# A change to a kernel

A Trainium2 kernel in Tile. Each change is traced through the code before it is run; then its result is given, and at the end why.

## The inputs

From the reference program:

~~~python
D_MODEL = 1024
BATCH = 1
SEQ = 512
DEPTH = 2
GRID_W = 64
CTX_LEN = 256
CONV_WIDTH = 512
CONV_K = 31
N_HEADS = 8
QK_DIM = 64
V_DIM = 2 * QK_DIM
ATTN_WIDTH = N_HEADS * V_DIM
QK_COLS = N_HEADS * 2 * QK_DIM
D_FF = 4 * D_MODEL
ROPE_BASE = 10000.0
N_FREQ_AXIS = QK_DIM // 4
Q_BLOCK = 128
EPS = 1e-6
CONV_OFF = 0
Q_OFF = CONV_OFF + 2 * CONV_WIDTH
K_OFF = Q_OFF + QK_COLS
V_OFF = K_OFF + QK_COLS
GATE_OFF = V_OFF + ATTN_WIDTH
IN_COLS = GATE_OFF + 2 * D_MODEL
kernel_name = "hybrid_conformer_diffattn_dit_block"
_drawn_inputs = setup_inputs
def setup_inputs(seed: int = 0) -> dict:
    key = jax.random.key(seed)
    ks = jax.random.split(key, 26)
    f = jnp.float32
    nrm = lambda k, shape, s: (jax.random.normal(k, shape, f) * s).astype(f)
    return {
        "x": nrm(ks[0], (BATCH, SEQ, D_MODEL), 1.0),
        "c": nrm(ks[1], (BATCH, D_MODEL), 1.0),
        "ctx": nrm(ks[2], (BATCH, CTX_LEN, D_MODEL), 1.0),
        "c_ctx": nrm(ks[3], (D_MODEL,), 1.0),
        "w_ada": nrm(ks[4], (DEPTH, D_MODEL, 6 * D_MODEL), 0.5 * D_MODEL ** -0.5),
        "b_ada": nrm(ks[5], (DEPTH, 6 * D_MODEL), 0.02),
        "norm1_g": 1.0 + nrm(ks[6], (DEPTH, D_MODEL), 0.02),
        "w_in": nrm(ks[7], (DEPTH, D_MODEL, IN_COLS), D_MODEL ** -0.5),
        "b_gate": nrm(ks[8], (DEPTH, 2 * D_MODEL), 0.02),
        "q_norm_g": 1.0 + nrm(ks[9], (DEPTH, QK_DIM), 0.02),
        "k_norm_g": 1.0 + nrm(ks[10], (DEPTH, QK_DIM), 0.02),
        "lam_q": nrm(ks[11], (DEPTH, 2, QK_DIM), 0.1),
        "lam_k": nrm(ks[12], (DEPTH, 2, QK_DIM), 0.1),
        "attn_norm_g": 1.0 + nrm(ks[13], (DEPTH, V_DIM), 0.02),
        "w_dw": nrm(ks[14], (DEPTH, CONV_K, CONV_WIDTH), CONV_K ** -0.5),
        "b_dw": nrm(ks[15], (DEPTH, CONV_WIDTH), 0.02),
        "conv_ln_g": 1.0 + nrm(ks[16], (DEPTH, CONV_WIDTH), 0.02),
        "conv_ln_b": nrm(ks[17], (DEPTH, CONV_WIDTH), 0.02),
        "w_conv_out": nrm(ks[18], (DEPTH, CONV_WIDTH, D_MODEL), CONV_WIDTH ** -0.5),
        "w_attn_out": nrm(ks[19], (DEPTH, ATTN_WIDTH, D_MODEL), ATTN_WIDTH ** -0.5),
        "w_out": nrm(ks[20], (DEPTH, D_MODEL, D_MODEL), D_MODEL ** -0.5),
        "norm2_g": 1.0 + nrm(ks[21], (DEPTH, D_MODEL), 0.02),
        "w_mlp1": nrm(ks[22], (DEPTH, D_MODEL, D_FF), D_MODEL ** -0.5),
        "w_mlp2": nrm(ks[23], (DEPTH, D_FF, D_MODEL), D_FF ** -0.5),
    }
def setup_inputs(seed=0):
    import zlib
    import numpy as np
    out = dict(_drawn_inputs(seed))
    spreads = {}
    factors = {'norm1_g': 8.0,
     'b_gate': 8.0,
     'q_norm_g': 8.0,
     'k_norm_g': 8.0,
     'lam_q': 6.775,
     'lam_k': 5.47,
     'attn_norm_g': 8.0,
     'b_dw': 8.0,
     'conv_ln_g': 8.0,
     'conv_ln_b': 8.0,
     'norm2_g': 4.277}
    for name, (base, spread) in spreads.items():
        noise = np.random.default_rng([zlib.crc32(name.encode()), seed]).standard_normal(out[name].shape)
        drawn = base * np.exp(spread * noise) if base else spread * noise
        out[name] = __import__('jax').numpy.asarray(drawn.astype(out[name].dtype))
    for name, factor in factors.items():
        out[name] = (out[name] * factor).astype(out[name].dtype)
    return out
~~~

## The kernel

This version passes the check below. Parts that the changes do not touch are left out, as marked.

~~~python
import math
from contextlib import ExitStack
import concourse.bass as bass
import concourse.tile as tile
from concourse import mybir
from concourse._compat import with_exitstack
F32 = mybir.dt.float32
F32R = mybir.dt.float32r
AF = mybir.ActivationFunctionType
ALU = mybir.AluOpType
AX = mybir.AxisListType
P = 128
D = 1024
KT = D // P
SEQ = 512
CTX = 256
NT = SEQ + CTX
NTT = NT // P
DEPTH = 2
H = 8
QK = 64
CW = 512
CT = CW // P
TAPS = 31
PAD = TAPS // 2
FF = 4096
EPS = 1e-6
Q_OFF = 2 * CW
K_OFF = Q_OFF + D
V_OFF = K_OFF + D
G_OFF = V_OFF + D
ZW = PAD + SEQ + PAD + CTX + PAD
ZC = PAD + SEQ + PAD
C_ID, C_ONE, C_SGN, C_COS, C_SIN, C_END = 0, 128, 256, 384, 640, 896
R_BADA, R_N1, R_N2, R_BG, R_BDW, R_LNG, R_LNB, R_ANG, R_C, R_CC, R_END = (
    0, 48, 56, 64, 80, 84, 88, 92, 93, 101, 109)
LAT = slice(0, SEQ)
CTXS = slice(SEQ, NT)
def f32(ap):
    return ap.bitcast(F32)
# ... lines 41 to 47 left out
):
    nc = tc.nc
    PSUM = bass.MemoryType.PSUM
    DRAM = bass.MemoryType.DRAM
    cpool = ctx.enter_context(tc.tile_pool(name="cpool", bufs=1))
    lpool = ctx.enter_context(tc.tile_pool(name="lpool", bufs=2))
    wpool = ctx.enter_context(tc.tile_pool(name="wpool", bufs=2))
    hpool = ctx.enter_context(tc.tile_pool(name="hpool", bufs=1))
    spool = ctx.enter_context(tc.tile_pool(name="spool", bufs=2))
    dpool = ctx.enter_context(tc.tile_pool(name="dpool", bufs=1, space=DRAM))
    psA = ctx.enter_context(tc.tile_pool(name="psA", bufs=2, space=PSUM))
    def mm_tile(name):
        return psA.tile([P, 512], F32, tag="mm", name=name)
    def split(hi, lo, src, lo_eng=None):
        nc.scalar.activation(out=hi, in_=src, func=AF.Copy)
        return (lo_eng or nc.vector).tensor_tensor(out=lo, in0=src, in1=f32(hi), op=ALU.subtract)
    def raw_slab(src, name):
        r = state["tp"].tile([P, KT, 256], F32, tag="raw", name=name, bufs=state["nraw"])
        nc.sync.dma_start(r, src)
        return r
    def load_slab(src, name, shape=(KT, 256), lo_eng=None):
        r = state["tp"].tile([P, *shape], F32, tag="raw", name=f"r_{name}", bufs=state["nraw"])
        if isinstance(src, (list, tuple)):
            for dst, s in src:
                nc.sync.dma_start(r[:, :, dst], s)
        else:
            state["load"] = nc.sync.dma_start(r, src)
        hi = wpool.tile([P, *shape], F32R, tag="whi", name=f"h_{name}")
        lo = wpool.tile([P, *shape], F32R, tag="wlo", name=f"l_{name}")
        half = shape[0] // 2
        engs = lo_eng if isinstance(lo_eng, tuple) else (lo_eng, lo_eng)
        with ExitStack() as behind:
            for ins in state["behind"]:
                behind.enter_context(tc.issue_after(ins))
            for n, (k, eng) in enumerate(zip((slice(0, half), slice(half, shape[0])), engs)):
                if n and state["turn"]:
                    behind.enter_context(tc.issue_after(state["turn"]))
                split(hi[:, k], lo[:, k], r[:, k], eng)
        return hi, lo
    def rows(src, col0, ncols):
        return src[:, col0 : col0 + ncols].rearrange("(k p) n -> p k n", p=P)
    def mm3(ps, st, mv, first, last):
        (sh, sl), (mh, ml) = st, mv
        nc.tensor.matmul(ps, sh, mh, start=first, stop=False)
        nc.tensor.matmul(ps, sh, ml, start=False, stop=False)
        nc.tensor.matmul(ps, sl, mh, start=False, stop=last)
    def fm_block(ps, w, m0, a, toks, nk=KT, lo_last=False):
# ... lines 95 to 106 left out
    cst = cpool.tile([P, C_COS], F32, name="cst")
# ... lines 108 to 110 left out
    fold32 = cpool.tile([P, 32], F32, name="fold32")
    nc.vector.tensor_reduce(out=fold32, in_=ident.rearrange("p (b r) -> p r b", b=4), axis=AX.X,
                            op=ALU.add)
    mhalf = cpool.tile([P, 8], F32, name="mhalf")
    nc.gpsimd.memset(mhalf, -0.5)
    xs_d = [dpool.tile([P, KT, NT], F32, name=f"xs_d{i}") for i in range(DEPTH)]
    at_d = [dpool.tile([H, P, NT], F32, name=f"at_d{i}") for i in range(DEPTH)]
    rs_d = [dpool.tile([H, SEQ if i == DEPTH - 1 else NT], F32, name=f"rs_d{i}")
            for i in range(DEPTH)]
    state = {"behind": (), "turn": None}
    both = nc.vector, nc.gpsimd
    first = {}
    def qk_slab(i, h, lo_eng=None):
        return load_slab([(slice(0, P), rows(w_in[i], Q_OFF + h * P, P)),
                          (slice(P, 256), rows(w_in[i], K_OFF + h * P, P))], f"wqk{i}_{h}",
                         lo_eng=lo_eng)
    def v_slab(i, pr, lo_eng=None):
        return load_slab(rows(w_in[i], V_OFF + 256 * pr, 256), f"wv{i}_{pr}", lo_eng=lo_eng)
    def layer_params(i):
        L = {}
        mi = state["mi"]
        sm = state["tp"].tile([P, 512], F32, tag="t2k", bufs=state["nt"], name=f"sm{i}")
        sm = sm[:, : 2 * P].rearrange("p (a b) -> p a b", a=2)
        nc.sync.dma_start(sm, small[i])
        ps = mi(f"smps{i}")
        for j in range(2):
            nc.tensor.transpose(ps[:, j * P : j * P + P], sm[:, j], ident)
        both = lpool.tile([P, 2, P], F32, tag="cols", name=f"cols{i}")
        nc.vector.tensor_copy(both.rearrange("p a b -> p (a b)"), ps[:, : 2 * P])
        cols = L["cols"] = both[:, 0]
        L["wdc"] = both[:, 1]
        tmp = state["tp"].tile([P, 512], F32, tag="t2k", bufs=state["nt"], name=f"lp{i}")
        gr = lpool.tile([P, 2, QK], F32, tag="gr", name=f"gr{i}", bufs=1)
        nc.sync.dma_start(gr[:, 0, :], q_norm_g[i].partition_broadcast(P))
        nc.sync.dma_start(gr[:, 1, :], k_norm_g[i].partition_broadcast(P))
        nc.vector.tensor_scalar(gr[:, 1, :], gr[:, 1, :], 8.0, None, ALU.mult)
        cs = state["tp"].tile([P, 512], F32, tag="t2k", bufs=state["nt"], name=f"cs{i}")
        nc.sync.dma_start(cs, consts[:, C_COS:C_END])
        cosT = cs[:, :256].rearrange("p (t d) -> p t d", t=4)
        sinT = cs[:, 256:].rearrange("p (t d) -> p t d", t=4)
        tC = lpool.tile([P, 4, 2, QK], F32, tag="tC", name=f"tC{i}", bufs=1)
        tS = lpool.tile([P, 4, 2, QK], F32, tag="tS", name=f"tS{i}", bufs=1)
        hq = QK // 2
        for s in range(2):
            nc.vector.tensor_tensor(
                out=tC[:, :, s, :], in0=cosT,
                in1=gr[:, s, :].unsqueeze(1).to_broadcast([P, 4, QK]), op=ALU.mult)
            for a, b in ((0, hq), (hq, 0)):
                nc.vector.tensor_tensor(
                    out=tS[:, :, s, a : a + hq], in0=sinT[:, :, a : a + hq],
                    in1=gr[:, s, b : b + hq].unsqueeze(1).to_broadcast([P, 4, hq]),
                    op=ALU.mult)
        L["gr"], L["tC"], L["tS"] = gr, tC, tS
        lam_init = 0.8 - 0.6 * math.exp(-0.3 * i)
        lq, lk = tmp[0:2, 2 * QK : 3 * QK], tmp[0:2, 3 * QK : 4 * QK]
        nc.sync.dma_start(lq, lam_q[i])
        nc.sync.dma_start(lk, lam_k[i])
        nc.vector.tensor_tensor(out=lq, in0=lq, in1=lk, op=ALU.mult)
        ls = tmp[0:2, 4 * QK : 4 * QK + 1]
        nc.vector.tensor_reduce(out=ls, in_=lq, axis=AX.X, op=ALU.add)
        nc.scalar.activation(out=ls, in_=ls, func=AF.Exp)
        ps = mi(f"lamps{i}")
        nc.tensor.matmul(ps[:, 0:1], cst[0:2, C_SGN : C_SGN + P], ls, start=True, stop=True)
        nlam = lpool.tile([P, 1], F32, tag="nlam", name=f"nlam{i}")
        nc.vector.tensor_scalar(nlam, ps[:, 0:1], -lam_init, None, ALU.add)
        L["nlam"] = nlam
        ag = lpool.tile([P, 1], F32, tag="ag", name=f"ag{i}")
        nc.vector.tensor_scalar(ag, cols[:, R_ANG : R_ANG + 1], 1.0 - lam_init, None, ALU.mult)
        L["ag"] = ag
        L["ad"] = lpool.tile([P, 2, 48], F32, tag="ad", name=f"ad{i}")
        L["A1"] = lpool.tile([P, 2, KT], F32, tag="A1", name=f"A1{i}")
        L["A2"] = lpool.tile([P, 2, KT], F32, tag="A2", name=f"A2{i}")
        return L
    def ada_slab(i, L, s):
        mi = state["mi"]
        r = raw_slab(rows(w_ada[i], 256 * s, 256), f"ada{i}_{s}")
        ps = mi(f"adaps{i}_{s}")
        for k in range(KT):
            j = k % 4
            nc.tensor.matmul(ps[32 * j : 32 * j + 32, :256], cvec[:, k, :], r[:, k, :],
                             start=k < 4, stop=k >= 4, tile_position=(0, 32 * j))
        if state["nt"] == 3:
            sb = state["tp"].tile([P, 512], F32, tag="t2k", bufs=3, name=f"adasb{i}_{s}")[:, :256]
        else:
            sb = spool.tile([P, 512], F32, tag="dg", name=f"adasb{i}_{s}", bufs=1)[:, :256]
        nc.scalar.activation(out=sb, in_=ps[:, :256], func=AF.Copy)
        pc = ps[:, 256:512]
        for m in range(2):
            nc.tensor.transpose(pc[:, m * P : m * P + P], sb[:, m * P : m * P + P], ident)
        ad = L["ad"][:, :, 2 * s : 2 * s + 2]
        for q in range(2):
            nc.vector.tensor_reduce(
                out=ad[:, q], in_=pc.rearrange("p (m j r) -> p m j r", m=2, j=4)[:, :, :, q],
                axis=AX.X, op=ALU.add)
        nc.vector.tensor_tensor(
            out=ad, in0=ad,
            in1=L["cols"][:, R_BADA + 2 * s : R_BADA + 2 * s + 2].unsqueeze(1)
            .to_broadcast([P, 2, 2]),
            op=ALU.add)
    def ada_rows(i, L):
        def fold(s0):
            ps = state["mi"](f"adaps{i}_{s0}")
            for c_ in range(4):
                nc.tensor.matmul(ps[32 * c_ : 32 * c_ + 32, :32], fold32, part[:, c_],
                                 start=True, stop=True, tile_position=(0, 32 * c_))
            nc.vector.tensor_tensor(
                out=L["ad"][:, :, 2 * s0 : 2 * s0 + 16].rearrange("p q (n m) -> p n q m", n=8),
                in0=ps[:, :32].rearrange("p (n q m) -> p n q m", n=8, q=2),
                in1=L["cols"][:, R_BADA + 2 * s0 : R_BADA + 2 * s0 + 16]
                .rearrange("p (n m) -> p n m", n=8).unsqueeze(2).to_broadcast([P, 8, 2, 2]),
                op=ALU.add)
        def load(n):
            r = state["rp"].tile([P, KT // 2, 256], F32, tag="araw", bufs=1, name=f"ar{i}_{n}")
            nc.sync.dma_start(r, rows(w_ada[i], 256 * (n // 2), 256)[:, 4 * (n % 2) : 4 * (n % 2) + 4])
            return r
        r = load(0)
        for n in range(48):
            s = n // 2
            if n % 2 == 0:
                a = state["tp"].tile([P, 512], F32, tag="t2k", bufs=state["nt"], name=f"adaac{i}_{s}")
                a = a.rearrange("p (q n) -> p q n", q=2)
            for j in range(4):
                k = 4 * (n % 2) + j
                for q in range(2):
                    if k == 0:
                        nc.scalar.activation(out=a[:, q], in_=r[:, j], func=AF.Copy,
                                             scale=cvec[:, k, q : q + 1])
                    else:
                        nc.vector.scalar_tensor_tensor(
                            out=a[:, q], in0=r[:, j], scalar=cvec[:, k, q : q + 1], in1=a[:, q],
                            op0=ALU.mult, op1=ALU.add)
            if n < 47:
                r = load(n + 1)
            yield
            if n % 2:
                if s % 8 == 0:
                    part = spool.tile([P, 4, P], F32, tag="dg", bufs=1, name=f"adp{i}_{s}")[:, :, :32]
                b = state["tp"].tile([P, 512], F32, tag="t2k", bufs=state["nt"], name=f"adat{i}_{s}")
                nc.vector.transpose(out=b, in_=a.rearrange("p q n -> p (q n)"))
                nc.vector.tensor_reduce(
                    out=part[:, :, 4 * (s % 8) : 4 * (s % 8) + 4].rearrange("p c n -> p n c"),
                    in_=b.rearrange("p (n c r) -> p n c r", n=4, c=4), axis=AX.X, op=ALU.add)
                if s % 8 == 7:
                    fold(s - 7)
    def ada_gain(L, which, ks=slice(0, KT)):
        par, r0, nm = ((1, R_N1, "A1"), (4, R_N2, "A2"))[which]
        for s in range(2):
            nc.vector.scalar_tensor_tensor(
                out=L[nm][:, s, ks], in0=L["ad"][:, s, par * KT + ks.start : par * KT + ks.stop],
                scalar=1.0, in1=L["cols"][:, r0 + ks.start : r0 + ks.stop],
                op0=ALU.add, op1=ALU.mult)
    def rstd_bcast(colsum, n, scale, name):
        ms = spool.tile([P, 8], F32, tag="ms", name=f"ms_{name}")
        nc.vector.tensor_scalar(ms[:, :n], colsum, scale, EPS, ALU.mult, ALU.add)
        nc.gpsimd.tensor_tensor(out=ms[:, :n], in0=ms[:, :n], in1=mhalf[:, :n], op=ALU.pow)
        dg = spool.tile([P, 4, P], F32, tag="dg", name=f"dg_{name}", bufs=1)
        for t in range(n):
            nc.vector.tensor_scalar(dg[:, t, :], ident, ms[:, t : t + 1], None, ALU.mult)
        return dg
    def bcast(ps, dg, n):
        nc.tensor.matmul(ps[:, : n * P], ones, dg[:, :n, :].rearrange("p t d -> p (t d)"),
                         start=True, stop=True)
    def norm_mod(xt, acc, toks, s, A, sh, hh, hl, name):
        mi = state["mi"]
        n = (toks.stop - toks.start) // P
        W = n * P
        ps = mi(f"nc_{name}")
        for t in range(n):
            lo = toks.start + t * P
            nc.tensor.matmul(ps[:, t : t + 1], acc[:, lo : lo + P], ones[:, 0:1],
                             start=True, stop=True)
        dg = rstd_bcast(ps[:, :n], n, 1.0 / D, name)
        rb = mi(f"nb_{name}")
        bcast(rb, dg, n)
        for k in range(KT):
            u = state["xp"].tile([P, 512], F32, tag="u", bufs=3, name=f"nu_{name}_{k}")
            nc.vector.scalar_tensor_tensor(
                out=u[:, :W], in0=xt[:, k, toks], scalar=A[:, s, k : k + 1], in1=rb[:, :W],
                op0=ALU.mult, op1=ALU.mult)
            o = u[:, :W] if k % 2 else hh[:, k, toks]
            nc.scalar.activation(out=o, in_=u[:, :W], func=AF.Identity, bias=sh[:, s, k : k + 1])
            if k % 2:
                low = split(hh[:, k, toks], hl[:, k, toks], u[:, :W], nc.gpsimd)
            else:
                nc.vector.scalar_tensor_tensor(
                    out=hl[:, k, toks], in0=u[:, :W], scalar=sh[:, s, k : k + 1],
                    in1=f32(hh[:, k, toks]), op0=ALU.add, op1=ALU.subtract)
        return low.ins
    def sumsq(acc, xt, k, toks, name):
        if k == 0:
            nc.scalar.activation(out=acc[:, toks], in_=xt[:, k, toks], func=AF.Square)
        else:
            sq = state["xp"].tile([P, 512], F32, tag="u", bufs=3, name=f"nsq_{name}_{k}")
            W = toks.stop - toks.start
            nc.scalar.activation(out=sq[:, :W], in_=xt[:, k, toks], func=AF.Square)
            nc.vector.tensor_tensor(out=acc[:, toks], in0=acc[:, toks], in1=sq[:, :W], op=ALU.add)
    xpool = tc.tile_pool(name="xpool0", bufs=1, side="right", reuse_waits="tile")
    xp = xpool.__enter__()
    mpool = tc.tile_pool(name="mi0", bufs=2, space=PSUM)
    mp = mpool.__enter__()
    state["mi"] = lambda name: mp.tile([P, 512], F32, tag="mi", name=name)
    state["tp"], state["nraw"], state["nt"] = xp, 4, 3
    XN = xp.tile([P, KT, NT], F32, tag="XN", name="XN0")
    X = xp.tile([P, KT, NT], F32, tag="X", name="X0")
    stp_ = tc.tile_pool(name="stage", bufs=4, reuse_waits="tile")
    stp = stp_.__enter__()
    xns = [stp.tile([P, D], F32, tag="xn", name=f"xn{t}", bufs=2) for t in range(NTT)]
    xrs = []
    for t in range(NTT):
        xr = stp.tile([P, D], F32, tag="xr", name=f"xr{t}", bufs=4)
# ... lines 321 to 323 left out
        if t == 1:
            L = layer_params(0)
    w_qk = qk_slab(0, 0, nc.gpsimd)
    def flip(dst, src, t, name):
        for h in range(2):
            ps = mm_tile(f"{name}_{h}")
            for k in range(4):
                nc.tensor.transpose(ps[:, k * P : k * P + P],
                                    src[:, (4 * h + k) * P : (4 * h + k + 1) * P], ident)
            o = dst[:, 4 * h : 4 * h + 4, t * P : t * P + P]
            i_ = ps.rearrange("p (k d) -> p k d", k=4)
            if h == 0:
                nc.scalar.activation(out=o, in_=i_, func=AF.Copy)
            else:
                nc.vector.tensor_copy(o, i_)
    rs = xp.tile([P, 8], F32, name="rs")
# ... lines 340 to 348 left out
    cvec = cpool.tile([P, KT, 32], F32, name="cvec")
    nc.gpsimd.memset(cvec, 0.0)
    sg = xp.tile([P, 16], F32, name="sg")
# ... lines 352 to 356 left out
    hh = hpool.tile([P, KT, NT], F32R, tag="hh", name="h1h_0")
    hl = hpool.tile([P, KT, NT], F32R, tag="hl", name="h1l_0")
    ps_qk = [mm_tile(f"qk0_0_{t}") if t < 2 else
             mp.tile([P, 512], F32, tag="q0", name=f"qk0_0_{t}", bufs=4) for t in range(NTT)]
    def qk_part(k):
        for t in range(NTT):
            ts = slice(t * P, t * P + P)
            mm3(ps_qk[t][:, :256], (hh[:, k, ts], hl[:, k, ts]),
                (w_qk[0][:, k, :], w_qk[1][:, k, :]), k == 0, k == KT - 1)
# ... lines 366 to 388 left out
    def turn_tile(name):
        return mp.tile([P, 512], F32, tag="q0", name=name, bufs=4)
    for i in range(DEPTH):
        last = i == DEPTH - 1
        groups = [LAT] if last else [LAT, CTXS]
# ... lines 394 to 396 left out
        cols = L["cols"]
        wi = w_in[i]
        qpool = tc.tile_pool(name=f"qpool{i}", bufs=2, side="right", reuse_waits="tile")
        qp = qpool.__enter__()
        apool = tc.tile_pool(name=f"apool{i}", bufs=2, reuse_waits="tile")
        ap = apool.__enter__()
        state["tp"], state["nraw"] = ap, 1
        def tp_tile(name):
            return pX.tile([P, 512], F32, tag="tp", name=name)
        def hst(k, t):
            s = slice(t * P, t * P + P)
            return hh[:, k, s], hl[:, k, s]
        zt = [None] * CT
        Z = None
        conv_w = {}
        CONV_NEXT = {("a", 0): ("a", 1), ("a", 1): ("g", 0), ("g", 0): ("g", 1)}
        def conv_load(part, s):
            return load_slab(rows(wi, (CW if part == "g" else 0) + 256 * s, 256), f"wc{part}{i}_{s}")
        def conv_a(s):
            nonlocal Z
            if Z is None:
                Z = qp.tile([P, CT, ZC if last else ZW], F32, tag="qk", name=f"z{i}")
# ... lines 419 to 421 left out
            for m in range(2):
                cc = 2 * s + m
                z = zt[cc] = Z[:, cc]
                for g in groups:
                    W = g.stop - g.start
# ... lines 427 to 433 left out
        def conv_g(s):
            w = conv_w.pop(("g", s), None) or conv_load("g", s)
            for m in range(2):
                cc = 2 * s + m
                for g in groups:
                    W = g.stop - g.start
# ... lines 440 to 442 left out
                    sgt = ap.tile([P, 768], F32, tag="e0", name=f"sg{i}_{cc}_{g.start}", bufs=2)
# ... lines 444 to 450 left out
        def gate_slab(half, s, lo_eng=None):
            wg[half, s] = load_slab(rows(wi, G_OFF + half * D + 256 * s, 256),
                                    f"wg{i}_{half}_{s}", lo_eng=lo_eng)
        def conv_g1_ahead():
            g = conv_g(1)
            yield next(g)
            gate_slab(1, 0, nc.gpsimd)
            yield from g
            gate_slab(1, 1)
        sqs = [ap.tile([P, 4, QK + 1], F32, tag=f"sqe{n}", name=f"sqe{i}_{n}", bufs=1) for n in range(2)]
# ... lines 461 to 465 left out
        def qk_head(h):
            pre = first.pop("ps") if h == 0 else []
            w = first.pop("w") if h == 0 else qk_slab(i, h, both)
            QA = qp.tile([P, 4 * NT + 2 * nv], F32R, tag="qk", name=f"qk{i}_{h}")
            QH = QA[:, : 4 * NT].rearrange("p (g d) -> p g d", g=4)
            QL = QA[:, 4 * NT :].rearrange("p (g d) -> p g d", g=2)
            R = ap.tile([P, NTT, 4], F32, tag="rqk", name=f"rqk{i}_{h}")
            QKt[h] = QH, QL
            def project(t):
# ... lines 475 to 478 left out
                rw = ap.tile([P, 4, QK], F32, tag="rw", name=f"rw{i}_{h}_{t}", bufs=4)
# ... lines 480 to 488 left out
                d = ap.tile([P, 4, 2, QK], F32, tag="dup", name=f"dup{i}_{h}_{t}", bufs=3)
                if t < 4:
                    a = ap.tile([P, 4, QK], F32, tag="sc", name=f"ra{i}_{h}_{t}", bufs=4)
                    b = ap.tile([P, 4, QK], F32, tag="sc", name=f"rb{i}_{h}_{t}", bufs=4)
# ... lines 493 to 525 left out
            def ctx_keys():
                ps = mm_tile(f"kc{i}_{h}")
                fm_block(ps[:, :CTX], w, P, lambda k: (hh[:, k], hl[:, k]), CTXS)
                kc = ap.tile([P, 4, QK], F32, tag="sc", name=f"kc{i}_{h}", bufs=4)
                kc = kc.rearrange("p g d -> p (g d)")
                nc.scalar.activation(out=kc, in_=ps[:, :CTX], func=AF.Copy)
                return kc
            def ctx_norm(kc):
# ... lines 534 to 536 left out
                rw = ap.tile([P, 4, QK], F32, tag="rw", name=f"rwc{i}_{h}", bufs=4)
# ... lines 538 to 546 left out
                d = ap.tile([P, 4, 2, QK], F32, tag="dup", name=f"dupc{i}_{h}", bufs=3)
# ... lines 548 to 552 left out
            def ctx_turn(d):
                tp = mm_tile(f"kcD{i}_{h}")
                for g in range(4):
                    nc.tensor.transpose(tp[:, g * P : g * P + P],
                                        d[:, g].rearrange("p a d -> p (a d)"), ident)
                tpv = tp.rearrange("p (j m d) -> p m j d", j=2, m=2)
                o = QH[:, 2:4, CTXS].rearrange("p m (j d) -> p m j d", j=2)
                nc.scalar.activation(out=o, in_=tpv, func=AF.Copy)
                nc.vector.tensor_tensor(out=o[QK:], in0=tpv[QK:], in1=f32(o[QK:]),
                                        op=ALU.subtract)
# ... lines 563 to 582 left out
        def with_late(gen):
            old, late[:] = list(late), []
            for c_ in gen:
                yield c_
                if old:
                    old.pop(0)()
                    yield 0.5
            for f_ in old:
                f_()
                yield 0.5
        def v_pair(pr):
            w = first.pop("v") if pr == 0 and "v" in first else v_slab(i, pr, both)
            vh, vl = (ap.tile([P, NTT, 256], F32R, tag=tg, name=f"{tg}{i}_{pr}")
# ... lines 596 to 605 left out
        def attend(h):
            QH, QL = QKt[h]
            vh, vl = Vt[h]
            U = {}
            def scores(t):
# ... lines 611 to 614 left out
                if j == 0:
                    ng = 2 if lat else 1
                    U[u] = dict(
                        nk=nk, kb=kb, gw=nk // ng,
                        wT=[[ap.tile([P, 3, 256], F32R, tag=tg, name=f"{tg}{i}_{h}_{u}_{g}",
                                     bufs=3) for tg in ("wth", "wtl")] for g in range(ng)],
                        es2=ap.tile([P, 2], F32, tag="es2", name=f"es2{i}_{h}_{u}"))
# ... lines 622 to 624 left out
                st = ap.tile([P, 8], F32, tag="st", name=f"st{nm}", bufs=4)
                for m in range(2):
                    S = pS.tile([P, 768], F32, tag="S", name=f"S{nm}_{m}")
# ... lines 628 to 638 left out
                    e = ap.tile([P, 768], F32, tag=f"e{m}", name=f"e{m}{nm}", bufs=2 - m)
# ... lines 640 to 653 left out
            def turn(t):
                u, j = t // 2, t % 2
                wt, gw = W.pop(t), U[u]["gw"]
                js = slice(j * P, j * P + P)
                for g, (th, tl) in enumerate(U[u]["wT"]):
                    tp = tp_tile(f"wT{i}_{h}_{t}_{g}")
                    for q in range(gw):
                        kk = g * gw + q
                        nc.tensor.transpose(tp[:, q * P : q * P + P],
                                            wt[:, kk * P : kk * P + P], ident)
                    split(th[:, :gw, js], tl[:, :gw, js],
                          tp[:, : gw * P].rearrange("p (q d) -> p q d", q=gw))
            def values(u):
                d = U[u]
                nk, kb, gw = d["nk"], d["kb"], d["gw"]
                av = pX.tile([P, 512], F32, tag="av", name=f"av{i}_{h}_{u}")
# ... lines 670 to 674 left out
                sq = ap.tile([P, 256], F32, tag="osq", name=f"osq{i}_{h}_{u}", bufs=1)
                nc.scalar.activation(out=sq, in_=av[:, :256], func=AF.Square)
                uo = ap.tile([P, 256], F32, tag="uo", name=f"uo{i}_{h}_{u}")
# ... lines 678 to 680 left out
            def finish(u):
                d = U.pop(u)
                pc = d["av"][:, 256:258]
                for j in range(2):
                    nc.tensor.matmul(pc[:, j : j + 1], d["sq"][:, j * P : j * P + P],
                                     ones[:, 0:1], start=True, stop=True)
                r = rsall[:, h * qt_n + 2 * u : h * qt_n + 2 * u + 2]
                for j in range(2):
                    nc.scalar.activation(out=r[:, j : j + 1], in_=pc[:, j : j + 1],
                                         func=AF.Identity, scale=1.0 / P,
                                         bias=d["es2"][:, j : j + 1])
                nc.gpsimd.tensor_tensor(out=r, in0=r, in1=mhalf[:, :2], op=ALU.pow)
            alone = h == H - 1
            W = {}
# ... lines 695 to 712 left out
        rsall = spool.tile([P, H * qt_n], F32, tag="rsall", name=f"rsall{i}", bufs=1)
        def spill_rstd():
            n = H * qt_n
            ps = mm_tile(f"rsT{i}")
            nc.tensor.transpose(ps[:n, :P], rsall, ident)
            row = spool.tile([P, 4, P], F32, tag="dg", name=f"rst{i}", bufs=1)[:, 0]
            nc.vector.tensor_copy(row[:n], ps[:n, :P])
            nc.sync.dma_start(rs_d[i].rearrange("h (t p) -> (h t) p", p=P), row[:n])
            yield 0.5
        def drain(gen):
            for _ in gen:
                pass
        def chain_(*gens):
            for g in gens:
                yield from g
        def with_carry(gen):
            old, carry[:] = list(carry), []
            for n, cst_ in enumerate(gen):
                yield cst_
                for _ in range(2):
                    if old:
                        c_, f_, a_ = old.pop(0)
                        f_(a_)
                        yield c_
            for c_, f_, a_ in old:
                f_(a_)
                yield c_
        def rest_of(steps):
            for c_, f_, a_ in steps:
                f_(a_)
                yield c_ + 2.0
        def merge(main, fill, ratio):
            due = 0.0
            for cst_ in main:
                due += cst_ * ratio
                while fill is not None and due > 0:
                    try:
                        due -= next(fill)
                    except StopIteration:
                        fill = None
            if fill is not None:
                drain(fill)
        def part(gen, n):
            for _ in range(n):
                c_ = next(gen, None)
                if c_ is None:
                    return
                yield c_
# ... lines 761 to 785 left out
        pspool = tc.tile_pool(name=f"psS{i}", bufs=2, space=PSUM, reuse_waits="tile")
        pS = pspool.__enter__()
        psx = tc.tile_pool(name=f"psX{i}", bufs=1, space=PSUM, reuse_waits="tile")
# ... lines 789 to 818 left out
        gpool = tc.tile_pool(name=f"gpool{i}", bufs=1, reuse_waits="tile")
        gp = gpool.__enter__()
        state["tp"], state["nraw"], state["nt"] = gp, 2, 4
        mcp = tc.tile_pool(name=f"psC{i}", bufs=2, space=PSUM, reuse_waits="tile")
        mc = mcp.__enter__()
        mip = tc.tile_pool(name=f"psM{i}", bufs=4, space=PSUM, reuse_waits="tile")
        mi_ = mip.__enter__()
        state["mi"] = lambda name: mi_.tile([P, 512], F32, tag="mi", name=name)
        def ps_for(g, name):
            if g.start:
                return mc.tile([P, 512], F32, tag="mc", name=name)
            return mm_tile(name)
        def g3(name, dt=F32):
            return gp.tile([P, NT], dt, tag="g3", name=name, bufs=16)
        wdc = L["wdc"]
        CV = nv if last else SEQ + PAD + CTX
        CA = qp.tile([P, CT, CV], F32, tag="qk", name=f"cacc{i}")
# ... lines 836 to 851 left out
        def some_taps(n):
            for _ in range(n):
                next(tap, None)
        branch = [(h, g) for g in groups for h in range(0, H, 512 // (g.stop - g.start))]
        ready = []
        def branch_load(h, g):
            W = g.stop - g.start
            per = 512 // W
            r = gp.tile([P, 512], F32, tag="t2k", bufs=4,
                        name=f"ar{i}_{h}_{g.start}").rearrange("p (h d) -> p h d", h=per)
            nc.sync.dma_start(r, at_d[i][h : h + per, :, g].rearrange("h p d -> p h d"))
            rb = gp.tile([P, 512], F32, tag="ar", bufs=3, name=f"arb{i}_{h}_{g.start}")
# ... lines 864 to 870 left out
        for half, lst in ((1, ga), (0, gc)):
            for s in range(4):
# ... lines 873 to 878 left out
                for m in range(2):
# ... lines 880 to 882 left out
                    for g in groups:
                        W = g.stop - g.start
# ... lines 885 to 893 left out
        CH = qp.tile([P, CT, nv], F32R, tag="qk", name=f"ch{i}")
        normed = []
        def layer_norm():
            bank, vs = {}, {}
            for a0, W, t0 in cgr:
                mu = bank[t0] = state["mi"](f"ln{i}_{t0}")
                tot = gp.tile([P, 512], F32, tag="ar", bufs=3, name=f"tot{i}_{t0}")[:, :W]
# ... lines 901 to 905 left out
                v = vs[t0] = gp.tile([P, 512], F32, tag="t2k", bufs=4, name=f"vs{i}_{t0}")
                for cc in range(CT):
# ... lines 908 to 912 left out
                    else:
                        sq = gp.tile([P, 512], F32, tag="ar", bufs=3, name=f"csq{i}_{t0}_{cc}")
# ... lines 915 to 926 left out
            for a0, W, t0 in cgr:
                rb = bank[t0]
                bcast(rb, dg[t0], W // P)
                for cc in range(CT):
# ... lines 931 to 935 left out
                    sgt = gp.tile([P, 512], F32, tag="ar", bufs=3, name=f"cs{i}_{t0}_{cc}")
# ... lines 937 to 943 left out
        while branch:
            if not ready:
                branch_load(*branch[0])
            (h, g), r = branch.pop(0), ready.pop(0)
            split(ah[:, h : h + r.shape[1], g], al[:, h : h + r.shape[1], g], r)
        for s in range(4):
            w = load_slab(rows(w_attn_out[i], 256 * s, 256), f"wao{i}_{s}")
            if not state.get("ada_done"):
                ada_slab(i, L, 16 + s)
            for g in groups:
                W = g.stop - g.start
                for m in range(2):
                    mb = 2 * s + m
                    ps = ps_for(g, f"ya{i}_{mb}_{g.start}")
                    fm_block(ps[:, :W], w, m * P, lambda k: (ah[:, k], al[:, k]), g)
                    nc.vector.tensor_tensor(out=ga[mb][:, g], in0=ga[mb][:, g], in1=ps[:, :W],
                                            op=ALU.mult)
                    if last and (s, m) == (3, 0):
                        next(ln, None)
                if s < 1 + last:
                    some_taps(per_ya)
# ... lines 965 to 967 left out
            if s >= last:
                next(ln, None)
        CL = hpool.tile([P, KT, NT], F32R, tag="hl", name=f"cl{i}")
        for cc in range(CT):
# ... lines 972 to 977 left out
        for s in range(2):
# ... lines 979 to 982 left out
            if not state.get("ada_done"):
                ada_slab(i, L, 20 + 2 * s)
                ada_slab(i, L, 21 + 2 * s)
            for m in range(4):
                mb = 4 * s + m
                for g in groups:
                    W = g.stop - g.start
                    ps = ps_for(g, f"yc{i}_{mb}_{g.start}")
                    fm_block(ps[:, :W], w, m * P, lambda k: (CH[:, k], CL[:, k]), g, nk=CT,
                             lo_last=True)
                    nc.vector.tensor_tensor(out=gc[mb][:, g], in0=gc[mb][:, g], in1=ps[:, :W],
                                            op=ALU.mult)
                rr = {}
                for g in groups:
                    rr[g.start] = gp.tile([P, 512], F32, tag="ar", bufs=3,
# ... lines 998 to 1001 left out
                ml[mb] = g3(f"ml{i}_{mb}", F32R)
                for g in groups:
                    split(mh[mb][:, g], ml[mb][:, g], rr[g.start])
        qpool.__exit__(None, None, None)
        if not state.get("ada_done"):
            ada_gain(L, 1)
        gate1 = L["ad"][:, :, 2 * KT : 3 * KT]
        sh2 = L["ad"][:, :, 3 * KT : 4 * KT]
        gate2 = L["ad"][:, :, 5 * KT : 6 * KT]
        xpool = tc.tile_pool(name=f"xpool{i + 1}", bufs=1, side="right", reuse_waits="tile")
        xp = xpool.__enter__()
        X = xp.tile([P, KT, NT], F32, tag="X", name=f"X{i + 1}")
        acc = xp.tile([P, NT], F32, tag="acc", name=f"acc{i}_2")
        state["xp"] = xp
        for k in range(KT):
            nc.sync.dma_start(X[:, k, :nv], xs_d[i][:, k, :nv])
        def residual(mb, g, ps, gate):
            W = g.stop - g.start
            s = int(g.start >= SEQ)
            state["done"] = nc.vector.scalar_tensor_tensor(
                out=X[:, mb, g], in0=ps[:, :W], scalar=gate[:, s, mb : mb + 1], in1=X[:, mb, g],
                op0=ALU.mult, op1=ALU.add).ins
        def out_block(w, s, g, m, hidden, gate, nm, stats):
            mb = 2 * s + m
            W = g.stop - g.start
            ps = ps_for(g, f"{nm}_{mb}_{g.start}")
            fm_block(ps[:, :W], w, m * P, hidden, g)
            residual(mb, g, ps, gate)
            if stats:
                sumsq(acc, X, mb, g, f"s{nm}_{g.start}")
        def out_slabs(load, hidden, gate, nm, norm=None, after=None, ahead=(), tick=None):
            for s in range(2 if norm else 4):
                w = load(s)
                for g in halves if norm else groups:
                    for m in range(2):
                        out_block(w, s, g, m, hidden, gate, nm, norm)
                        if tick and g is LAT:
                            tick()
                if after:
                    after(s)
            if norm:
                ws = {s: load(s) for s in (2, 3)}
                for g in halves:
                    for s in (2, 3):
                        for m in range(2):
                            out_block(ws[s], s, g, m, hidden, gate, nm, norm)
                        if g is halves[-1]:
                            if s - 2 < len(ahead):
                                ahead[s - 2]()
                    norm(g)
                if after:
                    after(2)
                    after(3)
        h2h = hpool.tile([P, KT, NT], F32R, tag="hh", name=f"h2h{i}")
        h2l = hpool.tile([P, KT, NT], F32R, tag="hl", name=f"h2l{i}")
        def norm2(g):
            norm_mod(X, acc, g, int(g.start >= SEQ), L["A2"], sh2, h2h, h2l, f"n2_{i}_{g.start}")
        w1 = {}
        def mlp1_slab(cch, s):
            w1[cch, s] = load_slab(rows(w_mlp1[i], 1024 * cch + 256 * s, 256),
                                   f"w1_{i}_{cch}_{s}", lo_eng=None if last else nc.gpsimd)
        out_slabs(lambda s: load_slab(rows(w_out[i], 256 * s, 256), f"wo{i}_{s}"),
                  lambda k: (mh[k], ml[k]), gate1, f"o{i}", norm2, None,
                  (lambda: mlp1_slab(0, 0), lambda: mlp1_slab(0, 1)))
        if not last:
            Ln = layer_params(i + 1)
            acc = xp.tile([P, NT], F32, tag="acc", name=f"acc{i}_3")
            rpool = tc.tile_pool(name="araw", bufs=1, reuse_waits="tile")
            state["rp"] = rpool.__enter__()
            ada_todo = ada_rows(i + 1, Ln)
            hh = hpool.tile([P, KT, NT], F32R, tag="hh", name=f"h1h_{i + 1}")
            hl = hpool.tile([P, KT, NT], F32R, tag="hl", name=f"h1l_{i + 1}")
        def ada_step():
            if not last:
                with tc.issue_after(state["done"]):
                    next(ada_todo, None)
        for cch in range(4):
            fh, fl = [None] * KT, [None] * KT
            def hidden(w, mb, m, g):
                W = g.stop - g.start
                ps = ps_for(g, f"f{i}_{cch}_{mb}_{g.start}")
                fm_block(ps[:, :W], w, m * P, lambda k: (h2h[:, k], h2l[:, k]), g)
                r = gp.tile([P, 512], F32, tag="ar", bufs=3, name=f"fr{i}_{cch}_{mb}_{g.start}")
                nc.scalar.activation(out=r[:, :W], in_=ps[:, :W], func=AF.Relu)
                nc.scalar.activation(out=fh[mb][:, g], in_=r[:, :W], func=AF.Square)
                nc.scalar.activation(out=r[:, :W], in_=r[:, :W], func=AF.Square)
                state["done"] = nc.vector.tensor_tensor(
                    out=fl[mb][:, g], in0=r[:, :W], in1=f32(fh[mb][:, g]), op=ALU.subtract).ins
            for mb in range(KT):
                fh[mb] = g3(f"fh{i}_{cch}_{mb}", F32R)
                fl[mb] = g3(f"fl{i}_{cch}_{mb}", F32R)
            for s0 in ((0, 2), (2, 3), (3, 4)) if cch == 0 else ((n, n + 1) for n in range(4)):
                for s in range(*s0):
                    if (cch, s) not in w1:
                        mlp1_slab(cch, s)
                ws = {s: w1.pop((cch, s)) for s in range(*s0)}
                for g in halves if cch == 0 and s0[0] == 0 else groups:
                    for s in range(*s0):
                        for m in range(2):
                            hidden(ws[s], 2 * s + m, m, g)
                            if g is LAT and (s, m) != (3, 1):
                                ada_step()
            fin = cch == 3
            if fin and not last:
                drain(ada_todo)
                ada_gain(Ln, 0)
            def norm1(g):
                if g is CTXS:
                    qk_start()
                state["n1"] = norm_mod(X, acc, g, int(g.start >= SEQ), Ln["A1"],
                                       Ln["ad"][:, :, 0:KT], hh, hl, f"n1_{i + 1}_{g.start}")
            def v_first():
                state["turn"] = state["n1"]
                first["v"] = v_slab(i + 1, 0, nc.gpsimd)
                state["turn"] = None
            def qk_start():
                w = first["w"]
                ps = first["ps"] = [(mm_tile if t < 2 else state["mi"])(f"qk{i + 1}_0_{t}")
                                    for t in range(4)]
                for k in range(KT):
                    for t in range(4):
                        ts = slice(t * P, t * P + P)
                        mm3(ps[t][:, :256], (hh[:, k, ts], hl[:, k, ts]),
                            (w[0][:, k, :], w[1][:, k, :]), k == 0, k == KT - 1)
            def after(s):
                if fin and not last:
                    nc.sync.dma_start(xs_d[i + 1][:, 2 * s : 2 * s + 2, :],
                                      X[:, 2 * s : 2 * s + 2, :])
                if fin and last:
                    for t in range(4):
                        ps = state["mi"](f"oT{s}_{t}")
                        for m in range(2):
                            nc.tensor.transpose(ps[:, m * P : m * P + P],
                                                X[:, 2 * s + m, t * P : t * P + P], ident)
                        ot = gp.tile([P, 512], F32, tag="t2k", bufs=4, name=f"ot{s}_{t}")
                        if t % 2:
                            nc.scalar.activation(out=ot[:, :256], in_=ps[:, :256], func=AF.Copy)
                        else:
                            nc.vector.tensor_copy(ot[:, :256], ps[:, :256])
                        nc.sync.dma_start(out[0, t * P : t * P + P, 256 * s : 256 * s + 256],
                                          ot[:, :256])
            out_slabs(
# ... lines 1144 to 1150 left out
        if not last:
# ... lines 1152 to 1154 left out
            L = Ln
# ... lines 1156 to 1160 left out
_INS = ['x', 'c', 'ctx', 'c_ctx', 'w_ada', 'b_ada', 'norm1_g', 'w_in', 'b_gate', 'q_norm_g',
        'k_norm_g', 'lam_q', 'lam_k', 'attn_norm_g', 'w_dw', 'b_dw', 'conv_ln_g', 'conv_ln_b',
        'w_conv_out', 'w_attn_out', 'w_out', 'norm2_g', 'w_mlp1', 'w_mlp2']
_OUTS = [((1, SEQ, D), 'float32')]
# ... lines 1165 to 1184 left out
def _small(g):
    import numpy as np
    a = np.zeros((DEPTH, P, 2, P), np.float32)
    for i in range(DEPTH):
        for r, v in ((R_BADA, g["b_ada"][i]), (R_N1, g["norm1_g"][i]), (R_N2, g["norm2_g"][i]),
                     (R_BG, g["b_gate"][i]), (R_BDW, g["b_dw"][i]), (R_LNG, g["conv_ln_g"][i]),
                     (R_LNB, g["conv_ln_b"][i]), (R_ANG, g["attn_norm_g"][i]),
                     (R_C, g["c"][0]), (R_CC, g["c_ctx"])):
            rows = v.reshape(-1, P)
            a[i, r : r + len(rows), 0] = rows
        a[i, : TAPS * CT, 1] = g["w_dw"][i].reshape(TAPS * CT, P)
    return a
def kernel(**inputs):
# ... lines 1198 to 1207 left out
    for name, a in given.items():
        arrays[f"in_{name}_dram"] = a
        args.append(nc.dram_tensor(f"in_{name}_dram", a.shape, _mybir.dt.from_np(a.dtype), kind="ExternalInput").ap())
    for i, (shape, dtype) in enumerate(_OUTS):
        dt = _mybir.dt.from_np(_np.dtype(dtype))
        args.append(nc.dram_tensor(f"out_{i}_dram", shape, dt, kind="ExternalOutput").ap())
# ... lines 1214 to 1219 left out
~~~

## The check

Each version is built for the chip and then run in the instruction-level simulator with its race detector on. The run must end, and the outputs must be finite and agree with the reference within bounds. A version can fail by a data race, a semaphore race, a deadlock, NaN or inf, wrong values, a read of memory that it has not written, or a refusal by the build. The simulator fills memory that was never written with NaN and refuses most reads of bytes that still belong to an earlier tile. Tile gives a tile its slot at its first write; tiles of one tag take their slots in the order in which the code first writes them, while other ready work may be reordered; a deadlock over slots is found when the kernel is built.

## Change 1, to the kernel above

~~~diff
--- before.py
+++ after.py
@@ -207,30 +207,34 @@
             in1=L["cols"][:, R_BADA + 2 * s : R_BADA + 2 * s + 2].unsqueeze(1)
             .to_broadcast([P, 2, 2]),
             op=ALU.add)
-    def ada_rows(i, L):
-        def fold(s0):
+    def ada_rows(groups):
+        steps = [(i, s0, ns, n) for i, s0, ns in groups for n in range(2 * ns)]
+        def fold(i, L, s0, ns, part):
             ps = state["mi"](f"adaps{i}_{s0}")
             for c_ in range(4):
-                nc.tensor.matmul(ps[32 * c_ : 32 * c_ + 32, :32], fold32, part[:, c_],
+                nc.tensor.matmul(ps[32 * c_ : 32 * c_ + 32, : 4 * ns], fold32, part[:, c_],
                                  start=True, stop=True, tile_position=(0, 32 * c_))
             nc.vector.tensor_tensor(
-                out=L["ad"][:, :, 2 * s0 : 2 * s0 + 16].rearrange("p q (n m) -> p n q m", n=8),
-                in0=ps[:, :32].rearrange("p (n q m) -> p n q m", n=8, q=2),
-                in1=L["cols"][:, R_BADA + 2 * s0 : R_BADA + 2 * s0 + 16]
-                .rearrange("p (n m) -> p n m", n=8).unsqueeze(2).to_broadcast([P, 8, 2, 2]),
+                out=L["ad"][:, :, 2 * s0 : 2 * (s0 + ns)].rearrange("p q (n m) -> p n q m", n=ns),
+                in0=ps[:, : 4 * ns].rearrange("p (n q m) -> p n q m", n=ns, q=2),
+                in1=L["cols"][:, R_BADA + 2 * s0 : R_BADA + 2 * (s0 + ns)]
+                .rearrange("p (n m) -> p n m", n=ns).unsqueeze(2).to_broadcast([P, ns, 2, 2]),
                 op=ALU.add)
-        def load(n):
-            r = state["rp"].tile([P, KT // 2, 256], F32, tag="araw", bufs=1, name=f"ar{i}_{n}")
-            nc.sync.dma_start(r, rows(w_ada[i], 256 * (n // 2), 256)[:, 4 * (n % 2) : 4 * (n % 2) + 4])
+        def load(step):
+            i, s0, _, n = step
+            r = state["rp"].tile([P, KT // 2, 256], F32, tag="araw", bufs=1, name=f"ar{i}_{s0}_{n}")
+            nc.sync.dma_start(
+                r, rows(w_ada[i], 256 * (s0 + n // 2), 256)[:, 4 * (n % 2) : 4 * (n % 2) + 4])
             return r
-        r = load(0)
-        for n in range(48):
-            s = n // 2
-            if n % 2 == 0:
-                a = state["tp"].tile([P, 512], F32, tag="t2k", bufs=state["nt"], name=f"adaac{i}_{s}")
+        r = load(steps[0])
+        for at, (i, s0, ns, n) in enumerate(steps):
+            L, s, h = state["mod"][i], n // 2, n % 2
+            if h == 0:
+                a = state["tp"].tile([P, 512], F32, tag="t2k", bufs=state["nt"],
+                                     name=f"adaac{i}_{s0 + s}")
                 a = a.rearrange("p (q n) -> p q n", q=2)
             for j in range(4):
-                k = 4 * (n % 2) + j
+                k = 4 * h + j
                 for q in range(2):
                     if k == 0:
                         nc.scalar.activation(out=a[:, q], in_=r[:, j], func=AF.Copy,
@@ -239,19 +243,20 @@
                         nc.vector.scalar_tensor_tensor(
                             out=a[:, q], in0=r[:, j], scalar=cvec[:, k, q : q + 1], in1=a[:, q],
                             op0=ALU.mult, op1=ALU.add)
-            if n < 47:
-                r = load(n + 1)
+            if at + 1 < len(steps):
+                r = load(steps[at + 1])
             yield
-            if n % 2:
-                if s % 8 == 0:
-                    part = spool.tile([P, 4, P], F32, tag="dg", bufs=1, name=f"adp{i}_{s}")[:, :, :32]
-                b = state["tp"].tile([P, 512], F32, tag="t2k", bufs=state["nt"], name=f"adat{i}_{s}")
+            if h:
+                if s == 0:
+                    part = spool.tile([P, 4, 4 * ns], F32, tag=f"adp{ns}", bufs=1, name=f"adp{i}_{s0}")
+                b = state["tp"].tile([P, 512], F32, tag="t2k", bufs=state["nt"],
+                                     name=f"adat{i}_{s0 + s}")
                 nc.vector.transpose(out=b, in_=a.rearrange("p q n -> p (q n)"))
                 nc.vector.tensor_reduce(
-                    out=part[:, :, 4 * (s % 8) : 4 * (s % 8) + 4].rearrange("p c n -> p n c"),
+                    out=part[:, :, 4 * s : 4 * s + 4].rearrange("p c n -> p n c"),
                     in_=b.rearrange("p (n c r) -> p n c r", n=4, c=4), axis=AX.X, op=ALU.add)
-                if s % 8 == 7:
-                    fold(s - 7)
+                if s == ns - 1:
+                    fold(i, L, s0, ns, part)
     def ada_gain(L, which, ks=slice(0, KT)):
         par, r0, nm = ((1, R_N1, "A1"), (4, R_N2, "A2"))[which]
         for s in range(2):
@@ -980,9 +985,6 @@
             w = load_slab(w_conv_out[i][:, 512 * s : 512 * s + 512]
                           .rearrange("(k p) n -> p k n", p=P), f"wco{i}_{s}", shape=(CT, 512))
             state["behind"] = ()
-            if not state.get("ada_done"):
-                ada_slab(i, L, 20 + 2 * s)
-                ada_slab(i, L, 21 + 2 * s)
             for m in range(4):
                 mb = 4 * s + m
                 for g in groups:
@@ -1035,7 +1037,7 @@
                 for g in halves if norm else groups:
                     for m in range(2):
                         out_block(w, s, g, m, hidden, gate, nm, norm)
-                        if tick and g is LAT:
+                        if tick and (g is LAT or norm and m):
                             tick()
                 if after:
                     after(s)
@@ -1056,25 +1058,28 @@
         h2l = hpool.tile([P, KT, NT], F32R, tag="hl", name=f"h2l{i}")
         def norm2(g):
             norm_mod(X, acc, g, int(g.start >= SEQ), L["A2"], sh2, h2h, h2l, f"n2_{i}_{g.start}")
+        if not last:
+            rpool = tc.tile_pool(name="araw", bufs=1, reuse_waits="tile")
+            state["rp"] = rpool.__enter__()
+            state["mod"] = {i: L}
+            ada_todo = ada_rows([(i, 20, 4)] + [(i + 1, 4 * n, 4) for n in range(6)])
+        def ada_step():
+            if not last:
+                with tc.issue_after(state["done"]):
+                    next(ada_todo, None)
         w1 = {}
         def mlp1_slab(cch, s):
             w1[cch, s] = load_slab(rows(w_mlp1[i], 1024 * cch + 256 * s, 256),
                                    f"w1_{i}_{cch}_{s}", lo_eng=None if last else nc.gpsimd)
         out_slabs(lambda s: load_slab(rows(w_out[i], 256 * s, 256), f"wo{i}_{s}"),
                   lambda k: (mh[k], ml[k]), gate1, f"o{i}", norm2, None,
-                  (lambda: mlp1_slab(0, 0), lambda: mlp1_slab(0, 1)))
+                  (lambda: mlp1_slab(0, 0), lambda: mlp1_slab(0, 1)), tick=ada_step)
         if not last:
             Ln = layer_params(i + 1)
             acc = xp.tile([P, NT], F32, tag="acc", name=f"acc{i}_3")
-            rpool = tc.tile_pool(name="araw", bufs=1, reuse_waits="tile")
-            state["rp"] = rpool.__enter__()
-            ada_todo = ada_rows(i + 1, Ln)
+            state["mod"][i + 1] = Ln
             hh = hpool.tile([P, KT, NT], F32R, tag="hh", name=f"h1h_{i + 1}")
             hl = hpool.tile([P, KT, NT], F32R, tag="hl", name=f"h1l_{i + 1}")
-        def ada_step():
-            if not last:
-                with tc.issue_after(state["done"]):
-                    next(ada_todo, None)
         for cch in range(4):
             fh, fl = [None] * KT, [None] * KT
             def hidden(w, mb, m, g):
@@ -1099,7 +1104,7 @@
                     for s in range(*s0):
                         for m in range(2):
                             hidden(ws[s], 2 * s + m, m, g)
-                            if g is LAT and (s, m) != (3, 1):
+                            if g is LAT and (s, m) != (3, 1) or g is not groups[0] and (s, m, s0[0]) == (1, 1, 0):
                                 ada_step()
             fin = cch == 3
             if fin and not last:
~~~

### Trace

1. Hunks in order.
 - `ada_rows(groups)`: a flat `steps` list; `fold` takes `i, L, s0, ns, part`. `part` moves from spool tag "dg" to a new tag `f"adp{ns}"` of shape [P, 4, 4*ns]. `L` is looked up in `state["mod"]`. Tags t2k, araw and mi are still used.
 - conv-out: `ada_slab(i, L, 20 + 2*s)` and `21 + 2*s` are removed (ad columns 40..47, mi banks, "dg").
 - `out_slabs`: the tick condition widens to `g is LAT or norm and m`.
 - The araw pool, `state["rp"]`, `state["mod"]`, `ada_todo` and `ada_step` move ahead of the w_out pass, which now gets `tick=ada_step`.
 - After `layer_params(i + 1)`: `state["mod"][i + 1] = Ln`.
 - The MLP tick gains one extra case.

2. Who writes the columns that the removed slabs wrote? Slab s writes `L["ad"][:, :, 2*s : 2*s+2]`, so slabs 20..23 wrote columns 40..47. That is exactly `gate2 = L["ad"][:, :, 5*KT : 6*KT]`. Group `(i, 20, 4)` writes `2*s0 : 2*(s0+ns)` = 40:48, the same range. `ada_gain(L, 1)` reads 32..39 and `sh2` is 24..31; slabs 16..19 are still called in the attention-out loop. Nothing that the w_out pass reads came from the removed calls.

3. Does the layer-0 fold precede the first gate2 read in program order? Call k of `next` runs iteration k-1, after the tail behind the previous yield. `fold` for steps 0..7 sits behind the eighth yield, so it runs in call 9.
 `halves` is defined in omitted lines; `if g is CTXS` in `norm1` shows that CTXS is in it for layer 0. With [LAT, CTXS], each s in 0, 1 gives LAT m=0, m=1 and CTXS m=1, so 3, and 6 in all. With LAT cut in two plus CTXS it is also 1+1+1 per s, so 6.
 MLP chunk 0 with s0=(0,2) then adds 4 LAT ticks plus one for CTXS in the first case. In the second it adds one per half, then 2 and 1 from the later pieces, so at least 11 in all. Call 9 therefore comes before chunk 0's second-matmul pass, where gate2 is first needed. Tile tracks the write-then-read, and this is closed.

4. Does iteration 8 look up `state["mod"][1]` before it exists? It runs in call 9, while the w_out pass makes only 6 calls and its second phase has no tick. `state["mod"][i + 1] = Ln` follows that pass. `load(steps[8])`, run inside iteration 7, uses only `w_ada[i]`. The key is present.

5. Names and closures. Inside the generator `i` is a local loop variable, and the fold runs before the loop rebinds it. At step 7, `fold(0, L, 20, 4, part)` gets layer 0's L. `load` unpacks its own `i`. `state["done"]` is set by `residual` inside `out_block`, before the first tick. For the last layer `ada_step` does nothing, so the unbound-in-that-iteration pool is not touched.

6. Shapes and indices. Step (0, 20, 4, n) loads columns `256*(20 + n//2)`, K half n%2: n=0 gives 5120, n=7 gives slab 23 at 5888, ending at 6144. Layer-1 groups start at 0, 4, ..., 20, so all 24 slabs are covered. Steps total 7*8=56.
 `part[:, :, 4*s : 4*s+4]` for s=0..3 fills all 16 columns before the fold reads `part[:, c_]`, so nothing unwritten is read. The four matmuls write `ps[32*c_ : +32, :16]`, one quadrant each with start=True; the PSUM page says the bits clear per bank and quadrant, so they do not disturb each other. The add reads `ps[:, :16]` as n=4, q=2, m=2 against bias columns 40..47, and the shapes [P,4,2,2] agree. It has one PSUM input and one SBUF input, which is legal on VectorE.

7. Is `part` safe while norm2 runs? It is live from call 3 (the tail of step 1) to call 9, and norm2's `rstd_bcast` needs spool "dg" with bufs=1 in between. Had `part` stayed in "dg", norm2's tile would wait on a fold that comes later in the code. The new tag "adp4" separates them. The next group's `part` is first written after the previous fold in code order, so one slot suffices.

8. t2k across `layer_params`: are 4 slots enough? After call 6, iterations 4 and 5 have filled accumulator a2; its transpose is behind that yield. `layer_params(1)` then takes sm, cs and tmp, so with a2 all four slots may be held when b2's turn comes in call 7. b2's writer reads a2, so a2's slot cannot free first.
 Must b2 take a2's slot? Tile allocates from a pool of free slots, and sm, cs and tmp end with readers that precede b2: the PE transposes for sm, the tC/tS products for cs, the lamps matmul for tmp. None depends on b2 or a2. sm, tmp and cs in turn need three slots beside a2, and b0, a1, b1 have had their last readers by call 5. There is no cycle. A strict rotation of slots would collide at distance 4, but that is not how slots are described.

9. araw with bufs=1: `load(steps[at + 1])` is written after all reads of the current r, so each DMA waits on earlier instructions only. It may be scheduled on the SP queue ahead of later w_out, w1 and parameter loads and may then delay them. What it waits for is the ACT and VectorE products of the step, which need only r, cvec and a t2k slot, and a `state["done"]` already emitted. The edges all point backwards.

10. Do added VectorE steps break the w_out pass? They write a, b, part and later ad, none of which X, acc, h2h or h2l share. Both SBUF inputs of `scalar_tensor_tensor` start at partition 0, so the quadrant warning does not apply. `fold` takes a mi bank briefly; norm2 has finished emitting its mi use before call 9.

11. Completion and space. Calls by the end: `drain(ada_todo)` at `fin` finishes anything left, before `ada_gain(Ln, 0)`; extra calls return None. The tick that the omitted second-matmul call passes is not visible, but the drain covers any count. The araw pool is the same 4 KiB, opened earlier with no other pool opened or closed between, so the nesting is unchanged. Growth is 4*16*4 = 256 bytes in spool; the total cannot be formed.

12. Weighing: no certain fault was met. The riskiest new access is the gate2 read now fed by the deferred fold, closed by the call count in step 3, where `fold` in call 9 precedes chunk 0's `residual`. Next is t2k occupancy in step 8, closed by allocation from free slots. A deadlock there, or lack of space for 256 bytes, is the remaining doubt. The forecast is that this version passes.

Verdict before the run: it passes the check (chance of passing: 84 in 100).

### Result

The version passed the check.

## Why change 1 passed

A near version read memory that it had not written, or went out of bounds:

~~~text
RuntimeError: Attempt to read data for sbuf tensor ad0_141 (id: 28) accessed memory that's uninitialized
~~~

From that version to this one:

~~~diff
--- before.py
+++ after.py
@@ -1038,5 +1038,5 @@
                     for m in range(2):
                         out_block(w, s, g, m, hidden, gate, nm, norm)
-                        if tick and g is LAT:
+                        if tick and (g is LAT or norm and m):
                             tick()
                 if after:
~~~

The risky place is gate2 of the first layer. The change removes `ada_slab(i, L, 20 + 2 * s)` and `ada_slab(i, L, 21 + 2 * s)`, so columns 40 to 47 of `L["ad"]` are now written only by the `fold` of group `(i, 20, 4)`. That fold sits behind the eighth `yield`, so it runs in the ninth `next`; `residual` of the first MLP chunk reads `gate2` afterwards.

`if tick and (g is LAT or norm and m):` keeps this right. Suppose `halves` holds two pieces of the latent range plus CTXS (its definition is left out). The w_out pass then ticks three times for each s in 0, 1, so six; chunk 0 adds three, two and one. Call 9 falls inside its first piece.

The near version has only `if tick and g is LAT`. No latent piece is then LAT, the w_out pass ticks zero times, and chunk 0 leaves the total at six, short of nine. Its message names `ad0_141`, uninitialized; the reader is likely `scalar=gate[:, s, mb : mb + 1]`. Had `halves` held LAT whole, the near version would have counted 4 + 8 = 12 and met the fold in time, so its failure supports the split.

The rule, that memory must be written before it is read, comes from the check, and the message shows it.

On a chip. No chip run of this version is shown, and a pass in the simulator leaves that open.

The trace in hindsight. Step 3 decided it, counting calls against the ninth `next`. Recounted for a latent range cut in two: 6 + 3 + 2 + 1 = 12, so "at least 11" holds; with LAT whole it is 6 + 8 = 14. Step 3 rested on the left-out definition of `halves` and covered both cases; step 11 left the tick of the omitted `out_slabs` call open, rightly. Step 8 rested on slots coming from a free pool, and the pass settles that doubt: the build found no deadlock over t2k. The pass also settles the doubt about 256 more bytes of spool. Step 7's account of `part` left in "dg" is not run.

To carry over. When work that writes a tile is moved into a generator advanced by ticks, count the `next` calls on every loop variant, identity tests such as `g is LAT` included, up to the first read, and remember that code behind a `yield` runs one call later.
